# A change to a kernel

A Trainium2 kernel in raw Bass. Each change is traced through the code before it is run; then its result is given, and at the end why.

## The inputs

From the reference program:

~~~python
D_MODEL = 2048
BATCH = 1
SEQ = 512
DEPTH = 1
CTX_LEN = 256
GRID_W = 64
N_DIR = 2
D_MIX = D_MODEL
SSD_WIDTH = D_MIX // 2
GDN_WIDTH = D_MIX - SSD_WIDTH
SSD_HEAD_DIM = 64
SSD_HEADS = SSD_WIDTH // SSD_HEAD_DIM
SSD_GROUPS = 2
SSD_HEADS_PER_GROUP = SSD_HEADS // SSD_GROUPS
SSD_STATE = 128
SSD_CONV_DIM = SSD_WIDTH + 2 * SSD_GROUPS * SSD_STATE
GDN_HEAD_DIM = 128
GDN_HEADS = GDN_WIDTH // GDN_HEAD_DIM
GDN_CONV_DIM = 3 * GDN_WIDTH
CONV_K = 5
CHUNK = 128
EPS = 1e-6
OFF_XBC = D_MIX
OFF_DT = OFF_XBC + SSD_CONV_DIM
OFF_QKV = OFF_DT + N_DIR * SSD_HEADS
OFF_BETA = OFF_QKV + GDN_CONV_DIM
OFF_ALPHA = OFF_BETA + N_DIR * GDN_HEADS
IN_DIM = OFF_ALPHA + N_DIR * GDN_HEADS
DEPTH_2 = 2
N_MEM = 256
W_MEM = D_MODEL // 4
W_CONV = (D_MODEL - W_MEM) // 2
W_DIFF = D_MODEL - W_MEM - W_CONV
W_MIX = W_CONV + W_DIFF + W_MEM
CONV_GROUP_DIM = 128
CONV_GROUPS = W_CONV // CONV_GROUP_DIM
CONV_WIDTH = 3
DIFF_V_DIM = 128
DIFF_HALF_DIM = 64
MEM_HEAD_DIM = 128
def setup_inputs(seed=0):
    out = dict(first_inputs(seed))
    for name, value in second_inputs(seed + 1).items():
        if name != "x":
            out[name + "_2"] = value
    return out
def setup_inputs(seed=0):
    import zlib
    import numpy as np
    out = dict(_drawn_inputs(seed))
    spreads = {}
    factors = {'c_ctx': 3.634,
     'b_ada': 3.205,
     'conv_ssd_b': 5.177,
     'ssd_d': 3.224,
     'ssd_norm_w': 2.763,
     'gdn_norm_w': 4.775,
     'conv_b_2': 6.095,
     'diff_q_norm_g_2': 7.679,
     'diff_k_norm_g_2': 8.0,
     'lambda_k2_2': 5.373,
     'diff_head_norm_g_2': 7.5,
     'mem_norm_g_2': 8.0,
     'mem_q_norm_g_2': 8.0,
     'mem_k_norm_g_2': 8.0}
    for name, (base, spread) in spreads.items():
        noise = np.random.default_rng([zlib.crc32(name.encode()), seed]).standard_normal(out[name].shape)
        drawn = base * np.exp(spread * noise) if base else spread * noise
        out[name] = jnp.asarray(drawn.astype(out[name].dtype))
    for name, factor in factors.items():
        out[name] = (out[name] * factor).astype(out[name].dtype)
    return out
~~~

## The kernel

This version passes the check below. Parts that the changes do not touch are left out, as marked.

~~~python
import numpy as np
import concourse.bass as bass
from concourse import mybir
from contextlib import ExitStack
F32 = mybir.dt.float32
F32R = mybir.dt.float32r
BF16 = mybir.dt.bfloat16
ACT = mybir.ActivationFunctionType
ALU = mybir.AluOpType
AX = mybir.AxisListType
P = 128
D = 2048
KT = D // P
LAT, CTX = 512, 256
TOK = LAT + CTX
EPS = 1e-6
GRID = 64
TAPS = 5
SSD_W, SSD_H, SSD_P, SSD_N, SSD_G = 1024, 16, 64, 128, 2
GDN_W, GDN_H = 1024, 8
# ... lines 21 to 25 left out
NSMALL = 2 * SSD_H + 4 * GDN_H
LCH, CCH = LAT // P, CTX // P
NCH = LCH + CCH
SCAN = ([LCH + c for c in range(CCH)] + list(range(LCH)),
        [LCH + c for c in range(CCH)][::-1] + list(range(LCH))[::-1])
BETA0, ALPHA0 = 2 * SSD_H, 2 * SSD_H + 2 * GDN_H
LAYERS = 2
W_CONV, W_DIFF, W_MEM = 768, 768, 512
IN2 = 4 * W_CONV + 4 * W_DIFF + 2 * W_MEM
MEMTOK = 256
# ... lines 36 to 83 left out
class Phase:
    def __init__(self, nc, name):
        self.nc, self.name, self.ctx, self.sems = nc, name, ExitStack(), []
# ... lines 87 to 94 left out
    def sb(self, name, shape, dt=F32):
        return self.ctx.enter_context(self.nc.sbuf_tensor(f"{self.name}_{name}", shape, dt))
    def pb(self, name, n=512):
        return self.ctx.enter_context(self.nc.psum_tensor(f"{self.name}_{name}", [P, n], F32))
    def sem(self, name):
        self.sems.append(self.nc.alloc_semaphore(f"{self.name}_{name}"))
        return self.sems[-1]
# ... lines 102 to 126 left out
def front(nc, dr, cols, ident, x_sb, rs):
    UK, UN, DEEP, SLOTS = 2, KT // 2, 6, 4
    NB, NK, LEAD = 3 * D // 512, LAYERS * 2 * W_MEM // 512, 4
    seq = [("a", b, u) for b in range(LEAD) for u in range(UN)]
# ... lines 131 to 133 left out
    NU = len(seq)
# ... lines 135 to 150 left out
    with Phase(nc, "front") as ph:
# ... lines 152 to 157 left out
        u_hi, u_lo = ph.sb("u_hi", [P, KT, MEMTOK], F32R), ph.sb("u_lo", [P, KT, MEMTOK], F32R)
# ... lines 159 to 164 left out
        hi_ready, lo_d, lo_p, unit_done = (ph.sem(n) for n in ("hi_ready", "lo_d", "lo_p", "unit_done"))
        c_loaded, ones_loaded, cols_loaded, mem_loaded = (ph.sem(n) for n in ("c_loaded", "ones_loaded", "cols_loaded", "mem_loaded"))
# ... lines 167 to 176 left out
        with nc.Block() as block:
# ... lines 178 to 213 left out
            def _(pe):
# ... lines 215 to 221 left out
                for i, (kind, b, u) in enumerate(seq):
# ... lines 223 to 230 left out
                    else:
# ... lines 232 to 237 left out
                        for k in range(UK):
                            kt = 2 * u + k
# ... lines 240 to 377 left out
class Stream:
    def __init__(self, ph, ctx=True, banks=True, uk=KT // 2, deep=2, slots=2):
        self.UK, self.U, self.deep, self.slots = uk, KT // uk, deep, slots
# ... lines 381 to 385 left out
        self.unit_done, self.bank_free = ph.sem("unit_done"), ph.sem("bank_free")
        self.lat = [[ph.pb(f"lat{s}{m}") for m in range(2)] for s in range(2)] if banks else None
        self.ctx = [ph.pb(f"ctx{s}") for s in range(2)] if banks and ctx else None
# ... lines 389 to 407 left out
    def products(self, pe, b, s, u_hi, u_lo, tiles=2, lat=True, ctx=True, u_ready=None):
        pe.wait_ge(self.bank_free, b + 1)
        for j in range(self.U):
            pe.wait_ge(self.lo_ready, b * self.U + (j + 1))
            for k in range(self.UK):
                kt = j * self.UK + k
                if u_ready is not None:
                    pe.wait_ge(u_ready, kt + 1)
                for m in range(tiles):
                    for wt, ut, p in ((self.whi, u_hi, 0), (self.whi, u_lo, 1), (self.wlo, u_hi, 2)):
                        w = wt[:, j % self.slots, k, m * P:(m + 1) * P]
                        head, last = kt == 0 and p == 0, kt == KT - 1 and p == 2
                        if lat:
                            mm = pe.matmul(self.lat[s][m][:], w, ut[:, kt, 0:LAT], start=head, stop=last)
                        if ctx:
                            mm = pe.matmul(self.ctx[s][:, m * CTX:(m + 1) * CTX], w, ut[:, kt, LAT if lat else 0:][:, 0:CTX],
                                           start=head and m == 0, stop=last, skip_group_check=True)
            mm.then_inc(self.unit_done, 1)
# ... lines 426 to 428 left out
W_UK = 4
W_U = KT // W_UK
W_TILES = [("s", 0), ("B", 0), ("C", 0)] + [("x", n) for n in range(4)] + [("k", n) for n in range(8)] + [("B", 1), ("C", 1)] \
    + [("z", n) for n in range(4)] + [("x", n) for n in range(4, 8)] + [("v", n) for n in range(8)] + [("q", n) for n in range(2)] \
    + [("z", n) for n in range(4, 8)] + [("q", n) for n in range(2, 8)] + [("z", n) for n in range(8, 16)]
def in_units(w_in):
# ... lines 435 to 438 left out
    for t, (kind, n) in enumerate(W_TILES):
# ... lines 440 to 445 left out
        out[t] = cut.reshape(W_U, W_UK, P, P).transpose(0, 2, 1, 3).reshape(W_U, P, W_UK * P)
# ... lines 447 to 449 left out
def project_and_scan(nc, dr, cols, rs, tq, ident):
    UK, DEEP, SLOTS, XR, OB = W_UK, 5, 4, 8, 3
# ... lines 452 to 459 stand in the diff
    def is_conv(t):
        return W_TILES[t][0] not in ("s", "z")
    def width(t):
        return LAT if W_TILES[t][0] in ("q", "z") else TOK
    convs = [t for t in range(len(W_TILES)) if is_conv(t)]
    conv_no = {t: n for n, t in enumerate(convs)}
    obs = [t for t, (kind, n) in enumerate(W_TILES) if kind in ("x", "k", "v", "q") or kind == "z" and n >= 8]
    ob_no = {t: n for n, t in enumerate(obs)}
    def stored_out(t):
        return W_TILES[t][0] != "x"
    def stores_upto(t):
        return sum(1 for o in obs[:ob_no[t] + 1] if ob_no[o] % OB == ob_no[t] % OB and stored_out(o))
    evac_at = {last[t] + 4: t for t in range(len(W_TILES))}
# ... lines 473 to 479 stand in the diff
            for part in range(2):
                turn_at.setdefault(last[t] + 3 + part, []).append((kinds, W_TILES[t][1], part))
        for j in range(4):
            turn_at.setdefault(last[tile_no["z", 4 * g + j]] + 5, []).append(("y", 4 * g + j, 0))
# ... lines 484 to 487 left out
    sum_at = {last[tile_no["z", n]] + 9: n for n in range(2 * 4)}
    norm_at = {max(i for i in sum_at if sum_at[i] // 4 == g) + 4: g for g in range(SSD_G)}
    steps = [(g, t, d) for g in range(SSD_G) for t in range(NCH) for d in range(2)]
# ... lines 491 to 498 stand in the diff
        whi, wlo = ph.sb("whi", [P, SLOTS, UK, P], F32R), ph.sb("wlo", [P, SLOTS, UK, P], F32R)
        obuf = ph.sb("obuf", [P, OB, TOK])
        sc = ph.sb("sc", [P, 2, KT])
        x_tok, b_tok, bcT = ph.sb("x_tok", [P, NCH, GW]), ph.sb("b_tok", [P, NCH, SSD_N]), ph.sb("bcT", [P, 2, TOK])
# ... lines 503 to 506 left out
        xr = area[:, 0:XR * TOK].rearrange("p (k t) -> p k t", k=XR)
        raw, xs, ab, ex, u, ln, sg, lnu = (area[0:NSMALL, n * TOK:(n + 1) * TOK] for n in range(8))
# ... lines 509 to 514 left out
        tmp = area[:, 3072:4096].rearrange("p (j n) -> p j n", j=2)
# ... lines 516 to 518 left out
        rsg = xw[:, 0, :]
# ... lines 520 to 525 stand in the diff
        sc_ready, scaled, moved, u_rounded, u_left = (ph.sem(n) for n in ("sc_ready", "scaled", "moved", "u_rounded", "u_left"))
        evacuated, taps_done, silu_done = ph.sem("evacuated"), ph.sem("taps_done"), ph.sem("silu_done")
        stored = [ph.sem(f"stored{j}") for j in range(OB)]
        zeroed, c_loaded, b_loaded, cum_loaded = ph.sem("zeroed"), ph.sem("c_loaded"), ph.sem("b_loaded"), ph.sem("cum_loaded")
        dec_d, dec_a, dec_p, dec_done, arow_stored = (ph.sem(n) for n in ("dec_d", "dec_a", "dec_p", "dec_done", "arow_stored"))
        turned, taken, cb_done, cb_taken = ph.sem("turned"), ph.sem("taken"), ph.sem("cb_done"), ph.sem("cb_taken")
# ... lines 532 to 538 stand in the diff
            return bc(ap, SSD_P, 2)
# ... lines 540 to 545 left out
        def target(t):
            kind, n = W_TILES[t]
            if kind in ("B", "C"):
                return bcT[:, "BC".index(kind), :]
            if kind == "z" and n < 8:
                return zt[:, n % 4, :]
            return obuf[:, ob_no[t] % OB, 0:width(t)]
# ... lines 553 to 560 left out
        def wait_target(eng, t):
# ... lines 562 to 571 left out
            elif ob_no[t] >= OB:
                o = obs[ob_no[t] - OB]
                if stored_out(o):
# ... lines 575 to 580 stand in the diff
                def load_x(k):
                    if k >= XR:
                        sp.wait_ge(u_left, k - XR + 1)
                    sp.dma_start(xr[:, k % XR, :], dr.xT[k * P:(k + 1) * P, :]).then_inc(x_loaded[k % XR], 16)
                def load_decay(n):
                    if n == 0:
                        sp.wait_ge(dec_done, 1)
                        sp.wait_ge(arow_stored, 16)
                    if n >= 2:
                        sp.wait_ge(m_ready, n - 1)
                    if n == HG:
                        sp.wait_ge(y_stored, 64)
# ... lines 593 to 607 stand in the diff
                        sp.dma_start(dsk[:], dr.ssd_d[0, :].partition_broadcast(P)).then_inc(c_loaded, 16)
                        sp.dma_start(cum[:, 0:2, :], dr.consts[:, C_CUM:C_CUM + 2 * P].rearrange("p (n q) -> p n q", n=2)).then_inc(cum_loaded, 16)
                        sp.dma_start(cum[:, 2, :], dr.consts[:, C_ONES:C_ONES + P]).then_inc(cum_loaded, 16)
                        sp.wait_ge(zeroed, 1)
# ... lines 612 to 625 stand in the diff
                        if is_conv(t):
                            sp.wait_ge(silu_done, conv_no[t] + 1)
                        else:
                            sp.wait_ge(evacuated, t + 1)
                        dst = {"q": dr.qT, "k": dr.kvT, "v": dr.kvT, "z": dr.zT}[kind]
                        row = n * P + (GDN_W if kind == "v" else 0)
                        sp.dma_start(dst[row:row + P, :], target(t)).then_inc(stored[ob_no[t] % OB], 16)
# ... lines 633 to 641 left out
            def _(pool):
                pool.wait_ge(c_loaded, 48)
                pool.wait_ge(dec_done, 1)
                def weigh(s):
                    g, t, d = s
                    n, r0 = st_no[s], d * SSD_H + g * HG
                    if n >= 2:
                        pool.wait_ge(st_done, n - 1)
                    pool.tensor_tensor(by_head(xw[:, n % 2, :]), by_head(x_tok[:, SCAN[d][t], :]), heads(tq[:, Q_DTEND, SCAN[d][t], r0:r0 + HG]), ALU.mult)\
                        .then_inc(xw_ready, 1)
                def mask(n):
                    pool.wait_ge(e_loaded[n % 2], 32 * (n // 2 + 1))
# ... lines 654 to 659 stand in the diff
                    if g:
# ... lines 661 to 703 stand in the diff
                    pe.wait_ge(taken, turn_no[e])
                    chunks = range(LCH) if part == 0 else range(LCH, NCH)
                    if kind == "y":
                        pe.wait_ge(y_ready, HG * (n // 4 + 1))
                    else:
                        t = tile_no["B" if kind == "b" else "x", n]
                        pe.wait_ge(silu_done, conv_no[t] + 1)
                    for c in chunks:
                        src = y[:, c, n % 4 * P:(n % 4 + 1) * P] if kind == "y" else target(t)[:, c * P:(c + 1) * P]
                        mm = pe.transpose(tb[:, (c - chunks[0]) * P:(c - chunks[0] + 1) * P], src, ident[:])
                    mm.then_inc(turned, 1)
                def cb_of(g):
                    pe.wait_ge(silu_done, conv_no[tile_no["C", g]] + 1)
                    if g == 0:
                        pe.wait_ge(dec_d, 6)
                    else:
                        pe.wait_ge(y_ready, HG * g)
# ... lines 721 to 723 left out
                def step(s):
                    g, t, d = s
                    c = SCAN[d][t]
                    if s in off_no:
                        pe.wait_ge(h_ready, st_no[g, t - 1, d] + 1)
                        pe.wait_ge(tmp_ready, off_no[s])
                        pe.matmul(s2[:], bcT[:, 1, c * P:(c + 1) * P], h[:, d, :], start=True, stop=True).then_inc(off_done, 1)
                    if s in st_no:
                        pe.wait_ge(xw_ready, st_no[s] + 1)
                        pe.wait_ge(h_ready, st_no[s])
                        if g:
                            pe.wait_ge(var_ready, g)
                        pe.matmul(s1[:], b_tok[:, c, :], xw[:, st_no[s] % 2, :], start=True, stop=True).then_inc(st_done, 1)
                def diag(n):
                    pe.wait_ge(m_ready, n + 1)
                    pe.wait_ge(y_ready, n)
                    for c in range(LCH):
                        mm = pe.matmul(nb[:, c * SSD_P:(c + 1) * SSD_P], M[:, n % 2, c, :], x_tok[:, c, n % HG * SSD_P:(n % HG + 1) * SSD_P],
# ... lines 742 to 763 stand in the diff
                        mm.then_inc(dec_p, 1)
                def between(i):
# ... lines 766 to 791 stand in the diff
                    mm.then_inc(unit_done, 1)
                    between(i)
            @block.scalar
            def _(act):
                def split(i):
                    act.wait_ge(w_loaded[i % DEEP], 16 * (i // DEEP + 1))
                    if i >= SLOTS:
                        act.wait_ge(unit_done, i - SLOTS + 1)
                    act.activation(whi[:, i % SLOTS, :, :], stage[:, i % DEEP, :, :], ACT.Copy).then_inc(hi_ready, 1)
                def round_u(k):
                    m0 = COL["mod"]
                    if k < KT:
                        act.wait_ge(scaled, k + 1)
                        for n, (at, w) in enumerate(((0, LAT), (LAT, CTX))):
# ... lines 806 to 831 stand in the diff
                            else:
# ... lines 833 to 849 stand in the diff
                        act.activation(lg, lg, ACT.Exp)
                        act.drain().then_inc(dec_a, 1)
                def exponential(n):
                    act.wait_ge(e_masked, n + 1)
                    for d in range(2):
                        for c in range(LCH):
                            op = act.activation(E[:, n % 2, d, c, :], E[:, n % 2, d, c, :], ACT.Exp,
# ... lines 857 to 869 stand in the diff
                        evacuate(evac_at[i])
                    if i in silu_at:
                        t = silu_at[i]
# ... lines 873 to 880 stand in the diff
                        if n >= 2:
                            act.wait_ge(summed, n - 1)
                        act.activation(tmp[:, n % 2, :], zt[:, n % 4, :], ACT.Square).then_inc(squared, 1)
# ... lines 884 to 887 left out
            def _(dve):
                def split(i):
                    dve.wait_ge(hi_ready, i + 1)
                    dve.tensor_tensor(wlo[:, i % SLOTS, :, :], stage[:, i % DEEP, :, :], whi[:, i % SLOTS, :, :].bitcast(F32), ALU.subtract)\
                        .then_inc(lo_ready, 1)
                def make_u(k):
# ... lines 894 to 908 stand in the diff
                        if tap:
                            dve.drain()
                        for x, o, w in views:
                            op = dve.scalar_tensor_tensor(out=o[:, :, b:w - z], in0=x[:, :, b + off:w - z + off], scalar=conv_cols(t, tap)[0],
# ... lines 913 to 930 stand in the diff
                        dve.drain()
                        dve.tensor_tensor(ln, ln, ex, ALU.mult)
# ... lines 933 to 939 stand in the diff
                        dve.tensor_scalar(rate[:], rate[:], -1.0, None, ALU.mult)
# ... lines 941 to 953 stand in the diff
                        dve.drain()
                        for r0, n in ((SSD_H, SSD_H), (ALPHA0 + GDN_H, GDN_H)):
                            dve.tensor_copy(cr(a)[:, :, r0:r0 + n], cr(three[1][:, 0:W])[:, :, r0:r0 + n])
                        dve.drain()
# ... lines 958 to 964 stand in the diff
                        dve.drain().then_inc(dec_d, 1)
                        dve.wait_ge(dec_a, 3)
                        dve.tensor_scalar(qc(Q_NEA)[:, :, ALPHA0:NSMALL], qc(Q_EA)[:, :, ALPHA0:NSMALL], -1.0, None, ALU.mult)
                        dve.tensor_tensor(qc(Q_DTEND)[:, :, 0:BETA0], qc(Q_DT)[:, :, 0:BETA0], cr(lg)[:, :, 0:BETA0], ALU.mult)
                        dve.tensor_tensor(qc(Q_BEND)[:, :, BETA0:ALPHA0], qc(Q_BETA)[:, :, BETA0:ALPHA0], cr(lg)[:, :, ALPHA0:NSMALL], ALU.mult)
                        dve.drain().then_inc(dec_done, 1)
                def take(e):
                    kind, n, part = e
                    dve.wait_ge(turned, turn_no[e] + 1)
                    if kind == "y":
                        dve.wait_ge(evacuated, tile_no["z", n] + 1)
# ... lines 976 to 978 left out
                    dst = b_tok[:, c0:c0 + nch, :] if kind == "b" else x_tok[:, c0:c0 + nch, n % 4 * P:(n % 4 + 1) * P]
                    dve.tensor_copy(dst, tb[:, 0:nch * P].rearrange("p (c e) -> p c e", c=nch)).then_inc(taken, 1)
                def step(s):
# ... lines 982 to 989 left out
                    if s in st_no:
                        hs = h[:, d, :]
                        dve.wait_ge(st_done, st_no[s] + 1)
                        if t == 0:
                            dve.tensor_copy(hs, s1[:]).then_inc(h_ready, 1)
                        else:
                            dve.tensor_tensor(by_head(hs), by_head(hs), heads(tq[:, Q_ETOT, c, r0:r0 + HG]), ALU.mult)
                            dve.drain()
                            dve.tensor_tensor(hs, hs, s1[:], ALU.add).then_inc(h_ready, 1)
                def weights(n):
                    dve.wait_ge(e_ready, n + 1)
                    for d in range(2):
                        for c in range(LCH):
                            dve.scalar_tensor_tensor(out=E[:, n % 2, d, c, :], in0=E[:, n % 2, d, c, :],
                                                     scalar=tq[:, Q_DT, c, n + d * SSD_H:n + d * SSD_H + 1], in1=cb[:, c, :], op0=ALU.mult, op1=ALU.mult)
                    dve.drain()
# ... lines 1006 to 1015 stand in the diff
                m0, w0 = COL["mod"] + KT, COL["pre_norm_w"]
                for n in range(2):
# ... lines 1018 to 1038 stand in the diff
                    if i - 4 in cb_at:
                        g = cb_at[i - 4]
# ... lines 1041 to 1047 stand in the diff
                    if i - 2 in norm_at:
                        g = norm_at[i - 2]
# ... lines 1050 to 1056 left out
def gdn(nc, dr, cols, tq, ident):
    HG = 4
    GW = HG * P
    LV = NLEVEL - 1
    with Phase(nc, "gdn") as ph:
# ... lines 1062 to 1073 left out
        attn, r, vn, vp, S = (ph.sb(n, [P, 2, GW]) for n in ("attn", "r", "vn", "vp", "S"))
# ... lines 1075 to 1083 left out
        c_loaded, eps_ready = ph.sem("c_loaded"), ph.sem("eps_ready")
# ... lines 1085 to 1109 left out
        with nc.Block() as block:
# ... lines 1111 to 1180 left out
            def _(pe):
                pe.wait_ge(c_loaded, 64)
                with pe.Fori(0, GDN_H // HG) as i:
# ... lines 1184 to 1249 left out
                    def scan(t, part):
                        for d in range(2):
                            c = SCAN[d][t]
                            at, lat = slice(c * P, (c + 1) * P), c < LCH
# ... lines 1254 to 1458 left out
def project_out(nc, dr, name, w_v, src_x, dst_x, cols, x, x_rs):
    NB = D // 256
# ... lines 1461 to 1467 left out
        y_loaded, x_loaded, c_loaded = [ph.sem(f"y_loaded{g}") for g in range(4)], ph.sem("x_loaded"), ph.sem("c_loaded")
        y_hi_ready, y_ready, zero_ready = ph.sem("y_hi_ready"), ph.sem("y_ready"), ph.sem("zero_ready")
# ... lines 1470 to 1606 left out
NU = len(UNITS)
U_OUT = 2 * N_IN
UK = KT // 2
# ... lines 1610 to 1625 left out
def layers(nc, dr, cols, ident, x, x_rs):
    NQ_ALL = LAYERS * NU
    DEEP, SLOTS, LEAD = 4, 4, 3
# ... lines 1629 to 1644 left out
        at = [(5, "mk", 0), (8, "mk", 1)]
# ... lines 1646 to 1662 left out
        at = [(6, "mv", 0), (7, "mv", 1)]
# ... lines 1664 to 1681 left out
        u_hi, u_lo = ph.sb("u_hi", [P, KT, LAT], F32R), ph.sb("u_lo", [P, KT, LAT], F32R)
# ... lines 1683 to 1705 left out
        hi_ready, lo_ready, unit_done = ph.sem("hi_ready"), ph.sem("lo_ready"), ph.sem("unit_done")
        u_made, u_rounded, u_left = (ph.sem(n) for n in ("u_made", "u_rounded", "u_left"))
        c_loaded, lam_loaded, mk_loaded, mv_loaded = (ph.sem(n) for n in ("c_loaded", "lam_loaded", "mk_loaded", "mv_loaded"))
# ... lines 1709 to 1807 left out
                def products(i, k, fresh):
                    l, j = divmod(i, NU)
                    t, h = UNITS[j]
                    kt = h * UK + k
                    if fresh:
                        u_ready(l, j, kt)
                    for n, (w, u) in enumerate(((whi, u_hi), (whi, u_lo), (wlo, u_hi))):
                        mm = pe.matmul(bank_of(t)[:], w[:, i % SLOTS, k, :], u[:, kt, :], start=(kt == n == 0), stop=(kt == KT - 1 and n == 2))
                    return mm
                def start_unit(i):
                    l, j = divmod(i, NU)
                    t, h = UNITS[j]
                    if h == 0:
                        first_use(l, t)
                    pe.wait_ge(lo_ready, i + 1)
# ... lines 1823 to 1893 left out
                def between(i):
                    for e in norm_at.get(i, ()):
                        if i % NU or norms[e][1] != "x":
                            sum_squares(e)
                    if i in score_at:
                        scores(*score_at[i])
                    if i in mscore_at:
                        mem_scores(*mscore_at[i])
                    for e in turn_at.get(i, ()):
                        turn(e)
                    if i in pv_at:
                        times_v(*pv_at[i])
                    if i in mpv_at:
                        mem_times_v(*mpv_at[i])
# ... lines 1908 to 1936 left out
                def split(i):
                    act.wait_ge(w_loaded[i % DEEP], 16 * (i // DEEP + 1))
                    if i >= SLOTS:
                        act.wait_ge(unit_done, i - SLOTS + 1)
                    act.activation(whi[:, i % SLOTS, :, :], stage[:, i % DEEP, :, :], ACT.Copy).then_inc(hi_ready, 1)
# ... lines 1942 to 2084 left out
                def split(i):
                    dve.wait_ge(hi_ready, i + 1)
                    dve.tensor_tensor(wlo[:, i % SLOTS, :, :], stage[:, i % DEEP, :, :], whi[:, i % SLOTS, :, :].bitcast(F32), ALU.subtract)\
                        .then_inc(lo_ready, 1)
# ... lines 2089 to 2192 left out
                def make_u(l, ks):
                    g0 = COL["norm_g_2"] + l * KT
                    for k in ks:
                        if k < KT:
                            dve.scalar_tensor_tensor(out=four[:, k % 4, :], in0=x[:, k, :], scalar=cols[:, g0 + k:g0 + k + 1], in1=x_rs[:],
                                                     op0=ALU.mult, op1=ALU.mult).then_inc(u_made, 1)
                        if k:
                            dve.wait_ge(u_rounded, 2 * KT * l + k)
                            dve.tensor_tensor(u_lo[:, k - 1, :], four[:, (k - 1) % 4, :], u_hi[:, k - 1, :].bitcast(F32), ALU.subtract).then_inc(u_left, 1)
# ... lines 2202 to 2298 left out
~~~

## The check

Each version is built for the chip and then run in the instruction-level simulator with its race detector on. The run must end, and the outputs must be finite and agree with the reference within bounds. A version can fail by a data race, a semaphore race, a deadlock, NaN or inf, wrong values, a read of memory that it has not written, or a refusal by the build. The simulator fills memory that was never written with NaN and refuses most reads of bytes that still belong to an earlier tile.

## Change 1, to the kernel above

~~~diff
--- before.py
+++ after.py
@@ -452,8 +452,8 @@
     GW, HG = SSD_W // SSD_G, SSD_H // SSD_G
     W = NCH * NSMALL
     tile_no = {tile: t for t, tile in enumerate(W_TILES)}
-    PAIR = 2
-    seq = [(t, h) for h in range(W_U) for t in range(PAIR)] + [(t, h) for t in range(PAIR, len(W_TILES)) for h in range(W_U)]
+    LEAD = 3
+    seq = [(t, h) for h in range(W_U) for t in range(LEAD)] + [(t, h) for t in range(LEAD, len(W_TILES)) for h in range(W_U)]
     NU = len(seq)
     last = [seq.index((t, W_U - 1)) for t in range(len(W_TILES))]
     TAIL = 12
@@ -473,7 +473,7 @@
     taps_at = {last[t] + 5: t for t in convs}
     silu_at = {last[t] + 6: t for t in convs}
     store_at = {last[t] + 12: t for t in obs if stored_out(t)}
-    SCAN0, HEAD0 = [33, 105], [56, 128]
+    SCAN0, HEAD0 = [33, 105], [36, 108]
     turns, turn_at = [], {}
     for g in range(SSD_G):
         for t, kinds in [(tile_no["B", g], "b")] + [(tile_no["x", 4 * g + j], "x") for j in range(4)]:
@@ -491,8 +491,12 @@
     step_at = {SCAN0[g] + 2 * (2 * t + d): (g, t, d) for g, t, d in steps}
     st_no = {s: n for n, s in enumerate(s for s in steps if s[1] < NCH - 1)}
     off_no = {s: n for n, s in enumerate(s for s in steps if t_lat(s[1]))}
-    head_at = {HEAD0[g] + 2 * n: g * HG + n for g in range(SSD_G) for n in range(HG)}
-    cb_at = {20: 0, last[tile_no["C", 1]] + 8: 1}
+    head_at = {HEAD0[g] + 4 * n: g * HG + n for g in range(SSD_G) for n in range(HG)}
+    def adds_before(i):
+        return sum(1 for j, s in step_at.items() if s in off_no and j + 4 < i)
+    def heads_before(i):
+        return sum(1 for j in head_at if j + 6 < i)
+    cb_at = {21: 0, last[tile_no["C", 1]] + 8: 1}
     with Phase(nc, "proj") as ph:
         u_hi, u_lo = ph.sb("u_hi", [P, KT, TOK], F32R), ph.sb("u_lo", [P, KT, TOK], F32R)
         stage = ph.sb("stage", [P, DEEP, UK, P])
@@ -520,6 +524,8 @@
         lat, ctx = ([ph.pb(f"{n}{j}") for j in range(2)] for n in ("lat", "ctx"))
         tb, s1, s2, nb = (ph.pb(n) for n in ("tb", "s1", "s2", "nb"))
         three = (s1, s2, nb)
+        def banks(t):
+            return (s1, s2) if t == LEAD - 1 else (lat[t % 2], ctx[t % 2])
         w_loaded = [ph.sem(f"w_loaded{j}") for j in range(DEEP)]
         hi_ready, lo_ready, unit_done = ph.sem("hi_ready"), ph.sem("lo_ready"), ph.sem("unit_done")
         x_loaded = [ph.sem(f"x_loaded{j}") for j in range(XR)]
@@ -532,7 +538,7 @@
         xw_ready, st_done, h_ready, off_done, tmp_ready, y_added = (
             ph.sem(n) for n in ("xw_ready", "st_done", "h_ready", "off_done", "tmp_ready", "y_added"))
         e_loaded, e_masked, e_ready, m_ready = [ph.sem(f"e_loaded{j}") for j in range(2)], ph.sem("e_masked"), ph.sem("e_ready"), ph.sem("m_ready")
-        diag_done, y_ready = ph.sem("diag_done"), ph.sem("y_ready")
+        diag_done, y_begun, y_ready = ph.sem("diag_done"), ph.sem("y_begun"), ph.sem("y_ready")
         squared, summed, var_ready, root_ready, y_out, y_stored = (
             ph.sem(n) for n in ("squared", "summed", "var_ready", "root_ready", "y_out", "y_stored"))
         def heads(ap):
@@ -575,6 +581,17 @@
                     eng.wait_ge(stored[ob_no[o] % OB], 16 * stores_upto(o))
                 else:
                     eng.wait_ge(turned, turn_no["x", W_TILES[o][1], 1] + 1)
+        def lead_in(split, make):
+            for i in range(LEAD * W_U):
+                if i < LEAD:
+                    split(i)
+                    if i < 2:
+                        make(i)
+                    continue
+                split(i)
+                for k in u_at.get(i, ()):
+                    make(k)
+        u_at = {3: range(2, 6), 4: range(6, 8), 5: range(8, 10), 6: range(10, 12), 7: range(12, 14), 8: range(14, 16), 9: range(16, 18)}
         with nc.Block() as block:
             @block.sync
             def _(sp):
@@ -593,15 +610,15 @@
                     for d in range(2):
                         sp.dma_start(E[:, n % 2, d, :, :].rearrange("p c q -> p (c q)"),
                                      dr.arow[n + d * SSD_H, 0:LAT].partition_broadcast(P)).then_inc(e_loaded[n % 2], 16)
+                x_at = {3: (3,), 4: (4, 5, 6, 7), 6: (8, 9), 7: (10, 11), 9: (12, 13), 10: (14, 15)}
                 for i in range(NU + TAIL):
+                    if i < 3:
+                        load_x(i)
                     if i < NU:
                         if i >= DEEP:
                             sp.wait_ge(lo_ready, i - DEEP + 1)
                         sp.dma_start(stage[:, i % DEEP, :, :].rearrange("p k n -> p (k n)"), dr.in_units[seq[i][0], seq[i][1]])\
                             .then_inc(w_loaded[i % DEEP], 16)
-                    if i in (1, 3):
-                        for k in range(2 * i - 2, 2 * i + 2):
-                            load_x(k)
                     if i == 4:
                         sp.dma_start(neg[:], dr.consts[:, C_NEG:C_NEG + 2 * P].rearrange("p (d q) -> p d q", d=2)).then_inc(c_loaded, 16)
                         sp.dma_start(ones[:], dr.consts[:, C_ONES:C_ONES + P]).then_inc(c_loaded, 16)
@@ -612,14 +629,14 @@
                         for n, (s, gd) in enumerate(((dr.ssd_dt_bias, dr.gdn_dt_bias), (dr.ssd_a_log, dr.gdn_a_log))):
                             sp.dma_start(bias[0:BETA0, n:n + 1], s.rearrange("a d h -> (d h) a")).then_inc(b_loaded, 16)
                             sp.dma_start(bias[ALPHA0:NSMALL, n:n + 1], gd.rearrange("a d h -> (d h) a")).then_inc(b_loaded, 16)
-                    if i in (6, 7):
-                        for k in range(4 * i - 16, 4 * i - 12):
+                    if i < LEAD * W_U and i >= 3:
+                        for k in x_at.get(i, ()):
                             load_x(k)
-                    if i == 27:
+                    if i == 29:
                         sp.wait_ge(dec_d, 6)
                         sp.dma_start(dr.arow, arow).then_inc(arow_stored, 16)
-                    if i - 3 in head_at:
-                        load_decay(head_at[i - 3])
+                    if i - 1 in head_at:
+                        load_decay(head_at[i - 1])
                     if i in store_at:
                         t = store_at[i]
                         kind, n = W_TILES[t]
@@ -654,6 +671,12 @@
                     for d in range(2):
                         op = pool.tensor_tensor(E[:, n % 2, d], E[:, n % 2, d], bc(neg[:, d, :], LCH, 1), ALU.add)
                     op.then_inc(e_masked, 1)
+                def add_off(i):
+                    n, c = off_no[step_at[i]], SCAN[step_at[i][2]][step_at[i][1]]
+                    pool.wait_ge(tmp_ready, n + 1)
+                    pool.wait_ge(y_ready, heads_before(i + 4))
+                    pool.drain()
+                    pool.tensor_tensor(y[:, c, :], y[:, c, :], tmp[:, n % 2, :], ALU.add).then_inc(y_added, 1)
                 for g in range(SSD_G):
                     mine = [s for s in steps if s[0] == g]
                     pool.wait_ge(taken, turn_no["x", 4 * g + 3, 1] + 1)
@@ -661,43 +684,40 @@
                         pool.wait_ge(y_out, 4 * g)
                     weigh(mine[0])
                     weigh(mine[1])
+                    mask(g * HG)
                     if g:
                         pool.wait_ge(turned, turn_no["y", 4 * g - 1, 0] + 1)
                     for c in range(LCH):
                         op = pool.tensor_tensor(by_head(y[:, c, :]), by_head(x_tok[:, c, :]), heads(dsk[:, g * HG:(g + 1) * HG]), ALU.mult)
-                    pool.drain()
-                    for e, s in enumerate(mine):
-                        if 2 <= e + 1 < len(mine) and mine[e + 1] in st_no:
-                            weigh(mine[e + 1])
-                        if e >= len(mine) - 2:
-                            mask(g * HG + e - len(mine) + 2)
-                        if s in off_no:
-                            n, c = off_no[s], SCAN[s[2]][s[1]]
-                            pool.wait_ge(tmp_ready, n + 1)
-                            pool.drain()
-                            pool.tensor_tensor(y[:, c, :], y[:, c, :], tmp[:, n % 2, :], ALU.add).then_inc(y_added, 1)
-                    for n in range(2, HG):
-                        mask(g * HG + n)
+                    op.then_inc(y_begun, 1)
+                    for i in range(SCAN0[g], HEAD0[g] + 4 * HG):
+                        if i + 2 in step_at and step_at[i + 2] in st_no and step_at[i + 2][1:] > (0, 1):
+                            weigh(step_at[i + 2])
+                        if i in step_at and step_at[i] in off_no:
+                            add_off(i)
+                        if i + 6 in head_at and head_at[i + 6] % HG:
+                            mask(head_at[i + 6])
             @block.tensor
             def _(pe):
                 def start_unit(i):
                     t, hu = seq[i]
-                    if hu == 0 and t >= 2:
-                        if is_conv(t - 2):
-                            pe.wait_ge(taps_done, conv_no[t - 2] + 1)
+                    before = t - 2 if t - 2 != LEAD - 1 else t - 4
+                    if hu == 0 and t >= LEAD:
+                        if is_conv(before):
+                            pe.wait_ge(taps_done, conv_no[before] + 1)
                         else:
-                            pe.wait_ge(evacuated, t - 1)
+                            pe.wait_ge(evacuated, before + 1)
                     pe.wait_ge(lo_ready, i + 1)
                 def products(i, k):
                     t, hu = seq[i]
                     kt = hu * UK + k
-                    if t < PAIR:
+                    if t < LEAD:
                         pe.wait_ge(u_left, kt + 1)
                     for n, (w, ut) in enumerate(((whi, u_hi), (whi, u_lo), (wlo, u_hi))):
                         at = dict(start=(kt == n == 0), stop=(kt == KT - 1 and n == 2))
-                        mm = pe.matmul(lat[t % 2][:], w[:, i % SLOTS, k, :], ut[:, kt, 0:LAT], **at)
+                        mm = pe.matmul(banks(t)[0][:], w[:, i % SLOTS, k, :], ut[:, kt, 0:LAT], **at)
                         if width(t) > LAT:
-                            mm = pe.matmul(ctx[t % 2][:, 0:CTX], w[:, i % SLOTS, k, :], ut[:, kt, LAT:TOK], **at)
+                            mm = pe.matmul(banks(t)[1][:, 0:CTX], w[:, i % SLOTS, k, :], ut[:, kt, LAT:TOK], **at)
                     return mm
                 def turn(e):
                     kind, n, part = e
@@ -742,22 +762,25 @@
                                        start=True, stop=True)
                     mm.then_inc(diag_done, 1)
                 def sum_squares(n):
+                    if n == 0:
+                        pe.wait_ge(c_loaded, 48)
                     pe.wait_ge(squared, n + 1)
                     pe.matmul(s1[:], ones[:], tmp[:, n % 2, :], start=(n % 4 == 0), stop=(n % 4 == 3)).then_inc(summed, 1)
                 def decay(i):
-                    if i == 13:
+                    if i == 16:
                         pe.wait_ge(dec_d, 3)
+                        pe.wait_ge(taps_done, conv_no[LEAD - 1] + 1)
                         for n, src in enumerate((ab, xs, sg)):
                             for c in range(NCH):
                                 mm = pe.transpose(three[n][:, c * NSMALL:(c + 1) * NSMALL], src[:, c * P:(c + 1) * P], ident[0:NSMALL, 0:NSMALL])
                         mm.then_inc(dec_p, 1)
-                    if i == 15:
+                    if i == 18:
                         pe.wait_ge(dec_d, 4)
                         pe.wait_ge(cum_loaded, 32)
                         for n in range(3):
                             mm = pe.matmul(three[n][:, 0:W], cum[:, n, :], lg, start=True, stop=True)
                         mm.then_inc(dec_p, 1)
-                    if i == 17:
+                    if i == 20:
                         pe.wait_ge(dec_d, 5)
                         for c in range(NCH):
                             mm = pe.transpose(three[c // LCH][0:NSMALL, (c % LCH) * P:(c % LCH + 1) * P], a[:, c * NSMALL:(c + 1) * NSMALL], ident[:])
@@ -766,26 +789,22 @@
                     decay(i)
                     if i in step_at:
                         step(step_at[i])
-                    if i - 2 in head_at:
-                        diag(head_at[i - 2])
+                    if i - 1 in head_at:
+                        diag(head_at[i - 1])
                     for e in turn_at.get(i, ()):
                         turn(e)
                     if i in cb_at:
                         cb_of(cb_at[i])
                     if i in sum_at:
                         sum_squares(sum_at[i])
-                pe.wait_ge(c_loaded, 48)
-                for i in range(0, PAIR * W_U, PAIR):
-                    for n in range(PAIR):
-                        start_unit(i + n)
-                    for k in range(UK):
-                        for n in range(PAIR):
-                            mm = products(i + n, k)
-                            if k == UK - 1:
-                                mm.then_inc(unit_done, 1)
-                    for n in range(PAIR):
-                        between(i + n)
-                for i in range(PAIR * W_U, NU):
+                for n in range(LEAD):
+                    start_unit(n)
+                for k in range(UK):
+                    for n in range(LEAD):
+                        mm = products(n, k)
+                        if k == UK - 1:
+                            mm.then_inc(unit_done, 1)
+                for i in range(LEAD, NU):
                     start_unit(i)
                     for k in range(UK):
                         mm = products(i, k)
@@ -806,26 +825,26 @@
                             op = act.activation(xr[:, k % XR, at:at + w], xr[:, k % XR, at:at + w], ACT.Identity,
                                                 bias=cols[:, m0 + 3 * KT * n + k:m0 + 3 * KT * n + k + 1], scale=sc[:, n, k:k + 1])
                         op.then_inc(moved, 1)
-                    if k:
+                    if 0 < k <= KT:
                         act.wait_ge(moved, k)
                         act.activation(u_hi[:, k - 1, :], xr[:, (k - 1) % XR, :], ACT.Copy).then_inc(u_rounded, 1)
                 def evacuate(t):
                     kind, n = W_TILES[t]
                     act.wait_ge(unit_done, last[t] + 1)
-                    s = t % 2
+                    lat_t, ctx_t = banks(t)
                     if kind == "s":
                         act.wait_ge(u_left, KT)
-                        act.activation(raw[:, 0:LAT], lat[s][0:NSMALL, :], ACT.Copy)
-                        act.activation(raw[:, LAT:TOK], ctx[s][0:NSMALL, 0:CTX], ACT.Copy)
+                        act.activation(raw[:, 0:LAT], lat_t[0:NSMALL, :], ACT.Copy)
+                        act.activation(raw[:, LAT:TOK], ctx_t[0:NSMALL, 0:CTX], ACT.Copy)
                         act.drain().then_inc(evacuated, 1)
                         return
                     wait_target(act, t)
                     dst = target(t)
                     if kind == "z":
-                        act.activation(dst, lat[s][:], ACT.Silu).then_inc(evacuated, 1)
+                        act.activation(dst, lat_t[:], ACT.Silu).then_inc(evacuated, 1)
                         return
                     mid, bcol = conv_cols(t, 2)
-                    for src, at, nt in ((lat[s][:], 0, LAT), (ctx[s][:, 0:CTX], LAT, CTX)):
+                    for src, at, nt in ((lat_t[:], 0, LAT), (ctx_t[:, 0:CTX], LAT, CTX)):
                         if at < width(t):
                             if bcol is None:
                                 op = act.activation(dst[:, at:at + nt], src, ACT.Copy, scale=mid)
@@ -833,17 +852,17 @@
                                 op = act.activation(dst[:, at:at + nt], src, ACT.Identity, scale=mid, bias=bcol)
                     op.then_inc(evacuated, 1)
                 def decay(i):
-                    if i == 12:
+                    if i == 15:
                         act.wait_ge(dec_d, 1)
                         act.activation(ab, xs, ACT.Abs)
                         act.activation(rate[:], bias[:, 1:2], ACT.Exp)
                         act.activation(ex, raw, ACT.Exp, scale=-1.0)
                         act.drain()
                         act.activation(ab, ab, ACT.Exp, scale=-1.0).then_inc(dec_a, 1)
-                    if i == 14:
+                    if i == 17:
                         act.wait_ge(dec_d, 2)
                         act.activation(lnu, u, ACT.Ln).then_inc(dec_a, 1)
-                    if i == 20:
+                    if i == 22:
                         act.wait_ge(dec_d, 5)
                         act.activation(qc(Q_EA), cr(a), ACT.Exp)
                         act.activation(qc(Q_ETOT), cr(tot), ACT.Exp)
@@ -857,13 +876,8 @@
                                                 bias=tq[:, Q_NA, c, n + d * SSD_H:n + d * SSD_H + 1])
                     op.then_inc(e_ready, 1)
                 act.wait_ge(sc_ready, 1)
-                for q in range(W_U):
-                    for n in range(PAIR):
-                        split(PAIR * q + n)
-                    for k in range(4 * q, 4 * q + 4):
-                        round_u(k)
-                round_u(KT)
-                for i in range(PAIR * W_U, NU + TAIL):
+                lead_in(split, round_u)
+                for i in range(LEAD * W_U, NU + TAIL):
                     if i < NU:
                         split(i)
                     if i in evac_at:
@@ -873,8 +887,8 @@
                         act.wait_ge(taps_done, conv_no[t] + 1)
                         act.activation(target(t), target(t), ACT.Silu).then_inc(silu_done, 1)
                     decay(i)
-                    if i - 1 in head_at:
-                        exponential(head_at[i - 1])
+                    if i in head_at:
+                        exponential(head_at[i])
                     if i in sum_at:
                         n = sum_at[i]
                         act.wait_ge(taken, turn_no["y", n, 0] + 1)
@@ -894,15 +908,15 @@
                     if k < KT:
                         dve.wait_ge(x_loaded[k % XR], 16 * (k // XR + 1))
                         dve.tensor_tensor(xr[:, k % XR, :], xr[:, k % XR, :], rs[:], ALU.mult).then_inc(scaled, 1)
-                    if k:
-                        dve.wait_ge(u_rounded, k)
-                        dve.tensor_tensor(u_lo[:, k - 1, :], xr[:, (k - 1) % XR, :], u_hi[:, k - 1, :].bitcast(F32), ALU.subtract).then_inc(u_left, 1)
+                    if k >= 2:
+                        dve.wait_ge(u_rounded, k - 1)
+                        dve.tensor_tensor(u_lo[:, k - 2, :], xr[:, (k - 2) % XR, :], u_hi[:, k - 2, :].bitcast(F32), ALU.subtract).then_inc(u_left, 1)
                 def taps(t):
                     dve.wait_ge(evacuated, t + 1)
-                    dst, s = target(t), t % 2
-                    views = [(lat[s][:].rearrange("p (r w) -> p r w", w=GRID), dst[:, 0:LAT].rearrange("p (r w) -> p r w", w=GRID), GRID)]
+                    dst, (lat_t, ctx_t) = target(t), banks(t)
+                    views = [(lat_t[:].rearrange("p (r w) -> p r w", w=GRID), dst[:, 0:LAT].rearrange("p (r w) -> p r w", w=GRID), GRID)]
                     if width(t) > LAT:
-                        views.append((ctx[s][:, 0:CTX].unsqueeze(1), dst[:, LAT:TOK].unsqueeze(1), CTX))
+                        views.append((ctx_t[:, 0:CTX].unsqueeze(1), dst[:, LAT:TOK].unsqueeze(1), CTX))
                     for tap in (0, 1, 3, 4):
                         off = tap - TAPS // 2
                         b, z = max(0, -off), max(0, off)
@@ -913,18 +927,18 @@
                                                           in1=o[:, :, b:w - z], op0=ALU.mult, op1=ALU.add)
                     op.then_inc(taps_done, 1)
                 def decay(i):
-                    if i == 11:
+                    if i == 14:
                         dve.wait_ge(evacuated, 1)
                         dve.wait_ge(b_loaded, 64)
                         dve.tensor_scalar(xs, raw, bias[:, 0:1], None, ALU.add).then_inc(dec_d, 1)
-                    if i == 13:
+                    if i == 16:
                         dve.wait_ge(dec_a, 1)
                         dve.tensor_scalar(u, ab, 1.0, None, ALU.add)
                         dve.tensor_scalar(ex, ex, 1.0, None, ALU.add)
                         dve.drain().then_inc(dec_d, 1)
                         dve.reciprocal(sg, ex)
                         dve.tensor_scalar(ln, u, -1.0, None, ALU.add)
-                    if i == 14:
+                    if i == 17:
                         dve.drain()
                         dve.tensor_tensor(ln, ab, ln, ALU.subtract)
                         dve.reciprocal(ex, u)
@@ -933,7 +947,7 @@
                         dve.tensor_scalar(xs, xs, 0.0, None, ALU.max)
                         dve.drain()
                         dve.tensor_tensor(xs, xs, ln, ALU.add)
-                    if i == 15:
+                    if i == 18:
                         dve.wait_ge(dec_a, 2)
                         dve.drain()
                         dve.tensor_tensor(xs, xs, lnu, ALU.add)
@@ -941,13 +955,13 @@
                         dve.drain()
                         dve.tensor_scalar(ab, xs, rate[:], None, ALU.mult)
                         dve.drain().then_inc(dec_d, 1)
-                    if i == 17:
+                    if i == 19:
                         dve.wait_ge(dec_p, 1)
                         dve.tensor_copy(lg, three[0][:, 0:W])
                         dve.tensor_copy(qc(Q_DT)[:, :, 0:BETA0], cr(three[1][:, 0:W])[:, :, 0:BETA0])
                         dve.tensor_copy(qc(Q_DT)[:, :, BETA0:ALPHA0], cr(three[2][:, 0:W])[:, :, BETA0:ALPHA0])
                         dve.drain().then_inc(dec_d, 1)
-                    if i == 19:
+                    if i == 21:
                         dve.wait_ge(dec_p, 2)
                         dve.tensor_copy(a, three[0][:, 0:W])
                         dve.tensor_copy(tot, three[2][:, 0:W])
@@ -958,7 +972,7 @@
                         dve.tensor_scalar(qc(Q_NA), cr(a), -1.0, None, ALU.mult)
                         dve.tensor_tensor(lg, tot, a, ALU.subtract)
                         dve.drain().then_inc(dec_d, 1)
-                    if i == 21:
+                    if i == 24:
                         dve.wait_ge(dec_p, 3)
                         for n, w in enumerate((LAT, CTX)):
                             dve.tensor_copy(arow[:, n * LAT:n * LAT + w], three[n][0:NSMALL, 0:w])
@@ -1006,10 +1020,11 @@
                     if n >= 2:
                         dve.wait_ge(diag_done, n - 1)
                     dve.tensor_tensor(M[:, n % 2], E[:, n % 2, 0], E[:, n % 2, 1], ALU.add).then_inc(m_ready, 1)
-                def add_head(n):
+                def add_head(n, i):
                     dve.wait_ge(diag_done, n + 1)
                     if n % HG == 0:
-                        dve.wait_ge(y_added, 2 * LCH * (n // HG + 1))
+                        dve.wait_ge(y_begun, n // HG + 1)
+                    dve.wait_ge(y_added, adds_before(i))
                     at = y[:, :, n % HG * SSD_P:(n % HG + 1) * SSD_P]
                     dve.tensor_tensor(at, at, nb[:, 0:LCH * SSD_P].rearrange("p (c e) -> p c e", c=LCH), ALU.add).then_inc(y_ready, 1)
                 dve.memset(bias[:], 0.0).then_inc(zeroed, 1)
@@ -1018,21 +1033,16 @@
                     dve.scalar_tensor_tensor(out=sc[:, n, :], in0=cols[:, m0 + 3 * KT * n:m0 + 3 * KT * n + KT], scalar=1.0, in1=cols[:, w0:w0 + KT],
                                              op0=ALU.add, op1=ALU.mult)
                 dve.drain().then_inc(sc_ready, 1)
-                for q in range(W_U):
-                    for n in range(PAIR):
-                        split(PAIR * q + n)
-                    for k in range(4 * q, 4 * q + 4):
-                        make_u(k)
-                make_u(KT)
-                for i in range(PAIR * W_U, NU + TAIL):
+                lead_in(split, make_u)
+                for i in range(LEAD * W_U, NU + TAIL):
                     if i < NU:
                         split(i)
                     if i - 4 in step_at:
                         step(step_at[i - 4])
                     if i in taps_at:
                         taps(taps_at[i])
-                    if i - 3 in head_at:
-                        weights(head_at[i - 3])
+                    if i - 2 in head_at:
+                        weights(head_at[i - 2])
                     for e in turn_at.get(i - 4, ()):
                         take(e)
                     decay(i)
@@ -1041,7 +1051,7 @@
                         dve.wait_ge(cb_done, g + 1)
                         dve.tensor_copy(cb[:].rearrange("p c q -> p (c q)"), nb[:])
                     if i - 6 in head_at:
-                        add_head(head_at[i - 6])
+                        add_head(head_at[i - 6], i)
                     if i in norm_at:
                         dve.wait_ge(summed, 4 * norm_at[i] + 4)
                         dve.tensor_scalar(rsg, s1[:], 1.0 / GW, EPS, ALU.mult, ALU.add).then_inc(var_ready, 1)
~~~

### Trace

1. Hunks in order.
 - `LEAD = 3`: three leading tiles interleaved. NU = 53·4 = 212; `last` = 9, 10, 11, then 4t+3.
 - `HEAD0` becomes 36/108, with head spacing 4. `adds_before`, `heads_before` are new, and `cb_at` moves to 21.
 - `banks(t)`: tile 2 uses PSUM `s1`, `s2`.
 - `y_begun` is a new semaphore; `lead_in`/`u_at` give a new ramp for ACT and DVE.
 - SP: `x_at` load order, arow store at 29, decay loads at head+1.
 - Pool: `add_off`, and `weigh`/`mask`/adds interleaved by index.
 - PE: `before`, `banks`, `c_loaded` wait moved, decay at 16/18/20, diag at head+1, new lead loop.
 - ACT: decay at 15/17/22, exponential at head. DVE: u_lo lags by two, decay at 14 to 24, weights at head+2, `add_head(n, i)`.

2. Does the ramp deadlock? PE units 0 to 2 need `lo_ready` 3, which comes from split(0..2) with no PE wait. Their k=3 products need `u_left` 4. `make_u(k)` now posts `u_left` k−1, so make_u(5) is needed; it sits at i=3, before split(4) waits `unit_done` 1. split(7) needs unit 3, whose kt=7 needs `u_left` 8, from make_u(9) at i=5. split(10) needs unit 6, kt=11, from make_u(13) at i=7. split(11) needs unit 7, with the same kt. make_u(17) gives `u_left` 16. No cycle among these.

3. Do the x loads keep up? SP i=4 issues x 4 to 7 behind `zeroed`, which DVE posts first. i=6 issues x 8, 9 after `u_left` 1, 2 and `lo_ready` 2; i=9 issues x 12, 13 after `u_left` 5, 6 and `lo_ready` 5; i=10 issues x 14, 15 after `u_left` 7, 8 and `lo_ready` 6. make_u(14) at i=8 needs split(8), hence unit 4 (kt 7), already available. Slot k%8 is refilled only after `u_left` k−7, posted by its last reader. round_u(17) does nothing because of `0 < k <= KT`; make_u(17) still waits `u_rounded` 16 from round_u(16).

4. Bank ownership. t=3 waits for tile 1 (`taps_done` 1) on lat[1]. t=4 has t−2 = 2 = LEAD−1, so `before` = 0, and waits `evacuated` 1 on lat[0]. t=5 waits for 3. Tile 2 is read from s1/s2 by ACT (i=15) and DVE taps (i=16). PE decay(16) next writes these banks after `taps_done, conv_no[LEAD - 1] + 1` = 2. No third bank user comes earlier. Eight banks remain eight.

5. Decay chain: `dec_d` 1..6 at DVE 14, 16, 18, 19, 21, 24; `dec_a` at ACT 15, 17, 22; `dec_p` at PE 16, 18, 20. PE blocked at between(16) needs DVE 18; split(18) needs `unit_done` 15, and 17 are posted. Between(18) needs DVE 19 (16 units); between(20) needs DVE 21 (18 units). cb_of(0) at 21 needs `dec_d` 6 at DVE 24: split(24) needs 21 units, with 22 posted. The turn at 13 needs silu(1) at ACT 16: split(16) needs 13 units, with 14 posted. The turn at 18 is behind decay(18) and needs silu(3) at ACT 21: 18 units, with 19 posted. All satisfiable. DVE copies cb at 25.

6. The removed PE wait `c_loaded` 48 guarded `ones`; its printed PE use is in `sum_squares`, where n == 0 waits again, and n = 0 comes first (index 80). `cum` has its own `cum_loaded` wait.

7. Now heads overlap the scan on y. Pool adds one chunk, all columns; DVE adds one head, all chunks, so every pair overlaps. Are all pairs ordered? Steps run at 33, 35, ..., 55; off steps at 41, ..., 55. The DVE index of an add is j+4: 45, ..., 59, odd. Heads land at 42, 46, ..., 70, even. No ties. add_off(41) waits `heads_before(45)` = 1; add_head(1) at 46 waits `adds_before(46)` = 1; add_head(7) at 70 waits 8. For g=1, off steps begin at 113 (index 117, odd) and heads at 114, 118, ..., 142, even; the counts carry 8 over from g=0. Each pair is ordered by one side or the other.

8. Initialisation of y: `y_begun` is posted on the last chunk's multiply, and add_head(0)/(8) wait for 1/2. Earlier chunks are the same engine's prior instructions in a strict FIFO queue, as the Trainium skill's PSUM page states for GpSimd. Same-engine visibility before an add has `pool.drain()`, and each core keeps its own partitions. Readers in `turn` wait `y_ready` 8, behind add_head(7), which waited `y_added` 8.

9. Scan/head deadlock, head n. Pool mask(n) sits at index 30+4n (mask(0) before the loop). It needs SP 37+4n, which waits `lo_ready` 33+4n, and `m_ready` n−1 from DVE 30+4n. Earlier in the pool, add_off(29+4n) needs DVE 33+4n, whose PE step is 29+4n. ACT exponential(n) at 36+4n has already split 36+4n. PE step(37+4n) waits `h_ready` for step 35+4n, at DVE 39+4n; DVE 38+4n first does add_head(n−1), needing PE diag at 33+4n and pool add_off(33+4n), whose tmp is DVE 37+4n. weigh for that PE step follows mask(n+1), needing SP 41+4n, i.e. split(36+4n). None looks forward.
 First: PE step(33) waits for pool behind DVE take at 35, whose split needs 32 units; 34 posted. Last in g=0: mask(7) at 58, head 64, diag 65, add 70.

10. Group 1: cb_of(1) at 75 waits `y_ready` 8 (DVE 70). Pool waits x takes at 106/107; ACT 108 waits mask(8), loaded by SP 109 after `y_stored` 64. DVE norm for g=0 is at 96 and 98. Where the y store is issued stands in left-out lines, so its place before 109 cannot be checked.

11. Slots: E[n%2] reloads only after `m_ready` n−1; M waits `diag_done` n−1; diag waits `y_ready` n before rewriting nb. cb was copied from nb earlier on DVE and its weights drain before `m_ready`. tmp occupies area 3072 to 4096; where E, M and y lie, and DVE's tmp wait, are in left-out lines. That scan and heads now live together makes an alias there a possible risk, but the printed names show no overlap. arow is stored before E is loaded (`arow_stored` 16).

12. Operand legality: s2[:,0:CTX] and s1 are F32 PSUM like lat/ctx; taps read one PSUM input each; Pool touches SBUF only.

13. Weighing: no certain or possible fault was found on printed lines. The riskiest access is the interleaved update of y by Pool and DVE; `dve.wait_ge(y_added, adds_before(i))` with `pool.wait_ge(y_ready, heads_before(i + 4))` closes it. Residual doubt lies in the unseen y store and buffer layout. The forecast is a pass.

Verdict before the run: it passes the check (chance of passing: 80 in 100).

### Result

The version passed the check. It also gave the right result on a Trainium2 chip.

## Why change 1 passed

A near version failed with a data race:

~~~text
RaceCondition: Single-core race (core 0)
READ(proj_area) without proper synchronization with prior op WRITE(proj_area) which is Pool instruction #62, but this READ is only synchronized with Pool instructions through #60.
Prior Instruction I-3273 :  PL TensorTensor out=[dt.float32@proj_area_set+5120:[[8192, 128], [1, 512]]] in=[dt.float32@proj_area_set+5120:[[8192, 128], [1, 512]], dt.float32@proj_area_set+3072:[[8192, 128], [1, 512]]] op=AluOpType.add  update:S[proj_y_added]++1
[cut]
~~~

From that version to this one:

~~~diff
--- before.py
+++ after.py
@@ -496,5 +496,5 @@
         return sum(1 for j, s in step_at.items() if s in off_no and j + 4 < i)
     def heads_before(i):
-        return sum(1 for j in head_at if j + 5 < i)
+        return sum(1 for j in head_at if j + 6 < i)
     cb_at = {21: 0, last[tile_no["C", 1]] + 8: 1}
     with Phase(nc, "proj") as ph:
@@ -1051,6 +1051,6 @@
                         dve.wait_ge(cb_done, g + 1)
                         dve.tensor_copy(cb[:].rearrange("p c q -> p (c q)"), nb[:])
-                    if i - 5 in head_at:
-                        add_head(head_at[i - 5], i)
+                    if i - 6 in head_at:
+                        add_head(head_at[i - 6], i)
                     if i in norm_at:
                         dve.wait_ge(summed, 4 * norm_at[i] + 4)
~~~

The easiest place to break is `y`. Pool's `add_off` rewrites one chunk across all columns, while DVE's `add_head` rewrites one head's columns across all chunks, so every pair overlaps. Only counted semaphores order them.

DVE posts the scan's `tmp` at index j + 4, that is 45, 47, ..., 59 in group 0. Head sums now fall at 36 + 4n + 6 = 42, 46, ..., 70. Odd never meets even, so for each pair either `dve.wait_ge(y_added, adds_before(i))` or `pool.wait_ge(y_ready, heads_before(i + 4))` names the earlier one. Group 1 has the same parity: 117, 119, ... against 114, 118, ....

The near version summed heads at `i - 5`: 41, 45, 49, .... Indices 45, 49, 53 and 57 tie with scan adds. There `j + 4 < i` leaves out the tied scan add, and `j + 5 < i`, called with i + 4, leaves out the tied head. Neither side waits.

The message fits: Pool #62 is the `add` that posts `proj_y_added`, and the READ is ordered only through #60. The reader is likely `add_head`, since the message does not name it. The rule, from the code, is that two strict counts order a pair only if their indices differ; the message shows the race.

The trace in hindsight. The forecast was right. Step 7 decided it: it asked whether any scan add and head sum share an index, found odd against even, and checked that one side's count covers each pair. The near version breaks exactly that property.

Recounted: the off steps at 41 to 55, heads at 42 to 70, `heads_before(45)` = 1, `adds_before(46)` = 1, and the ramp and decay waits of steps 2 to 5.

Steps 10 and 11 rested partly on left-out lines: where the y store is issued, and where E, M and y lie. The pass settles both doubts for the simulator. The chip run's right result supports them but proves no ordering there.

To carry over. When two engines update overlapping parts of one buffer and each waits on a count of the other's earlier indices, list both index sequences. At a tie, two strict comparisons leave the pair with no order.
